# A change to a kernel

A Trainium2 kernel in Tile for eight cores. Each change is traced through the code before it is run; then its result is given, and at the end why.

## The inputs

From the reference program:

~~~python
D_MODEL = 1024
BATCH = 1
SEQ = 1024
DEPTH = 1
SSM_EXPAND = 2
SSM_D_INNER = SSM_EXPAND * D_MODEL
SSM_HEAD_DIM = 64
SSM_HEADS = SSM_D_INNER // SSM_HEAD_DIM
SSM_GROUPS = 8
SSM_STATE = 128
SSM_CONV = 4
SSM_CHUNK = 256
SSM_XBC = SSM_D_INNER + 2 * SSM_GROUPS * SSM_STATE
SC_WIDTH = D_MODEL
SC_CONV = 3
D_IN_PROJ = SSM_D_INNER + SSM_XBC + SSM_HEADS + 4 * SC_WIDTH
SPLIT_Z = SSM_D_INNER
SPLIT_XBC = SPLIT_Z + SSM_XBC
SPLIT_DT = SPLIT_XBC + SSM_HEADS
SPLIT_SCB = SPLIT_DT + SC_WIDTH
SPLIT_SCC = SPLIT_SCB + SC_WIDTH
SPLIT_SCX = SPLIT_SCC + SC_WIDTH
N_BRANCH = 2
DN_ALPHA = (2 * DEPTH) ** 0.25
DN_BETA = (8 * DEPTH) ** -0.25
LN_EPS = 1e-5
RMS_EPS = 1e-5
DT_MIN = 1e-3
DT_MAX = 1e-1
kernel_name = "hybrid_ssd_shortconv_gated_merge"
_drawn_inputs = setup_float32
def setup_float32(seed: int = 0) -> dict:
    key = jax.random.key(0)
    ks = jax.random.split(key, 20)
    f32 = jnp.float32
    nrm = lambda k, shape, sc: jax.random.normal(k, shape, f32) * sc
    u_dt = jax.random.uniform(ks[7], (DEPTH, SSM_HEADS), f32)
    dt0 = jnp.exp(u_dt * (math.log(DT_MAX) - math.log(DT_MIN)) + math.log(DT_MIN))
    dt_bias = dt0 + jnp.log(-jnp.expm1(-dt0))
    return {
        "x": nrm(ks[0], (BATCH, SEQ, D_MODEL), 1.0),
        "c": nrm(ks[1], (BATCH, D_MODEL), 1.0),
        "w_mod": nrm(ks[2], (DEPTH, D_MODEL, 3 * D_MODEL), 0.5 * D_MODEL ** -0.5),
        "b_mod": nrm(ks[3], (DEPTH, 3 * D_MODEL), 0.01),
        "w_in": nrm(ks[4], (DEPTH, D_MODEL, D_IN_PROJ), D_MODEL ** -0.5),
        "conv_ssm_w": nrm(ks[5], (DEPTH, SSM_CONV, SSM_XBC), SSM_CONV ** -0.5),
        "conv_ssm_b": nrm(ks[6], (DEPTH, SSM_XBC), 0.01),
        "dt_bias": dt_bias,
        "a_log": jnp.log(jax.random.uniform(ks[8], (DEPTH, SSM_HEADS), f32, 1.0, 16.0)),
        "d_skip": 1.0 + nrm(ks[9], (DEPTH, SSM_HEADS), 0.1),
        "ssm_norm_w": 1.0 + nrm(ks[10], (DEPTH, SSM_D_INNER), 0.1),
        "conv_sc_w": nrm(ks[11], (DEPTH, SC_CONV, SC_WIDTH), SC_CONV ** -0.5),
        "w_branch_a": nrm(ks[12], (DEPTH, SSM_D_INNER, D_MODEL), DN_BETA * SSM_D_INNER ** -0.5),
        "w_branch_b": nrm(ks[13], (DEPTH, SC_WIDTH, D_MODEL), DN_BETA * SC_WIDTH ** -0.5),
        "w_gate": nrm(ks[14], (DEPTH, D_MODEL, N_BRANCH * D_MODEL), D_MODEL ** -0.5),
        "b_gate": nrm(ks[15], (DEPTH, N_BRANCH * D_MODEL), 0.01),
        "w_out": nrm(ks[16], (DEPTH, D_MODEL, D_MODEL), DN_BETA * D_MODEL ** -0.5),
        "ln_g": 1.0 + nrm(ks[17], (DEPTH, D_MODEL), 0.1),
        "ln_b": nrm(ks[18], (DEPTH, D_MODEL), 0.01),
    }
def setup_float32(seed=0):
    import zlib
    import numpy as np
    out = dict(_drawn_inputs(seed))
    spreads = {}
    factors = {'b_mod': 8.0,
     'conv_ssm_b': 8.0,
     'd_skip': 8.0,
     'ssm_norm_w': 6.386,
     'b_gate': 30.065,
     'ln_b': 5.848}
    for name, (base, spread) in spreads.items():
        noise = np.random.default_rng([zlib.crc32(name.encode()), seed]).standard_normal(out[name].shape)
        drawn = base * np.exp(spread * noise) if base else spread * noise
        out[name] = __import__('jax').numpy.asarray(drawn.astype(out[name].dtype))
    for name, factor in factors.items():
        out[name] = (out[name] * factor).astype(out[name].dtype)
    return out
def setup_inputs():
    return {k: jnp.asarray(v).astype(jnp.bfloat16) for k, v in setup_float32(0).items()}
~~~

## The kernel

This version passes the check below. Lines that stand in the diff are not repeated here, as marked.

~~~python
from concourse import mybir
import concourse.bass as bass
from concourse.libnrt import logical_to_physical_core_id, PhysicalAddress, get_fabric
A = mybir.AluOpType
AF = mybir.ActivationFunctionType
BF = mybir.dt.bfloat16
F32 = mybir.dt.float32
I32 = mybir.dt.int32
AX = mybir.AxisListType
SP = mybir.EngineType.SP
POOL = mybir.EngineType.Pool
ALPHA = 2.0 ** 0.25
ALLC = ("core_a", "core_b", "hbm")
def input_shard_spec():
    return {
        "c": (None, ALLC),
        "w_mod": (None, ALLC, None),
        "dt_bias": (None, ALLC),
        "a_log": (None, ALLC),
        "d_skip": (None, ALLC),
        "ssm_norm_w": (None, ALLC),
        "conv_sc_w": (None, None, ALLC),
    }
def core_address(logical, node):
    return PhysicalAddress.from_phys(
        logical_to_physical_core_id(logical, node, trn_type="TRN2"), node_id=node)
def route_mask(a, b):
    return get_fabric().get_dma_mask(a.rid, int(a.se_id), b.rid, int(b.se_id))
def kernel(tc, ins, outs):
    nc = tc.nc
    groups = [list(range(8))]
    V, S, P, T, SY = nc.vector, nc.scalar, nc.gpsimd, nc.tensor, nc.sync
    def after(a, b, sync=True):
        kind = mybir.DependencyClass.Sync if sync else mybir.DependencyClass.NoSync
        tc.add_manual_dep(a.ins, b.ins.name, mybir.DependencyInfo(kind, mybir.DependencyReason.DATA))
# ... lines 36 to 42 stand in the diff
            return wp.tile(shape, dt, name=name, tag=name, bufs=bufs)
        def ps(tag, shape, dt=F32):
            return pp.tile(shape, dt, name="p_" + tag, tag=tag, bufs={"mm": 3, "tr": 2, "cs": 2, "y": 1}[tag])
        modall = keep("modall", [128, 8, 16], F32)
        gatall = keep("gatall", [128, 8, 8], F32)
        ub = keep("ub", [128, 2, 8, 512])
        uT = [ub[:, h] for h in range(2)]
        yrecv = [keep(f"yrecv{h}", [128, 8, 192]) for h in range(2)]
# ... lines 51 to 57 stand in the diff
            def broadcast(slot, out, src, **kw):
                inc = cc.remote_dma_broadcast_einops(out, src, remote_sem=cc.sems[slot], **kw)
                cc.wait_inc(cc.sems[slot], inc, acquire=[out])
            gather_all = dict(repeat="R p f -> S p R f")
            wmod = wo[:, 0:3, :].rearrange("p a b -> p (a b)")
            xo = keep("xo", [128, 1024])
            ccol = keep("ccol", [128, 1])
# ... lines 65 to 72 stand in the diff
            win_d = ins["w_in"][0].rearrange("(k p) n -> p k n", p=128)
# ... lines 74 to 82 stand in the diff
            ones = keep("ones", [128, 128])
            P.memset(ones[:], 1.0)
            def select(dst, src, op, step=1):
                P.affine_select(out=dst, in_=src, pattern=[[step, 128]], compare_op=op, fill=0.0,
                                base=0, channel_multiplier=-step)
            select(ident[:], ones[:], A.is_equal)
            warm = keep("warm", [128, 1])
            S.activation(warm[:], ones[:, 0:1], AF.Identity)
            mhalf = keep("mhalf", [128, 4], F32)
            P.memset(mhalf[:], -0.5)
            def rsqrt(v, n):
                y = work("rs_y", [128, 4], F32)
                P.tensor_tensor(y[:, 0:n], v, mhalf[:, 0:n], op=A.pow)
                return y[:, 0:n]
            p_mod = ps("cs", [128, 24])
            modv = keep("modv", [128, 24], F32)
            for j in range(16):
# ... lines 100 to 119 stand in the diff
            st = keep("ln_st", [128, 12], F32)
            mv = keep("ln_mv", [128, 2], F32)
            for q in range(2):
                V.bn_stats(st[:, 6 * q:6 * q + 6], xo[:, 512 * q:512 * q + 512])
            V.bn_aggr(mv[:], st[:])
            V.tensor_scalar(mv[:, 1:2], mv[:, 1:2], 1e-5, None, op0=A.add)
            r = rsqrt(mv[:, 1:2], 1)
            xn = keep("xn", [128, 1024])
            for q in range(2):
                V.tensor_scalar(xn[:, 512 * q:512 * q + 512], xo[:, 512 * q:512 * q + 512], mv[:, 0:1], r,
                                op0=A.subtract, op1=A.mult)
# ... lines 131 to 141 stand in the diff
            usend = keep("usend", [128, 2, 8, 64])
            for k in range(8):
                src = pts[k % 2][:, k // 2, :].rearrange("p (h t) -> p h t", h=2)
                if k % 2 == 0:
                    last_u = V.tensor_scalar(usend[:, :, k, :], src, ss_[:, 8 + k:9 + k], ss_[:, k:k + 1],
                                             op0=A.mult, op1=A.add)
                else:
                    last_us = S.activation(usend[:, :, k, :], src, AF.Identity, scale=ss_[:, 8 + k:9 + k],
                                 bias=ss_[:, k:k + 1])
# ... lines 151 to 165 stand in the diff
                SY.dma_start(out=wb[:, 2 * q:2 * q + 2, :], in_=wbd[:, 2 * q:2 * q + 2, :])
            wad = ins["w_branch_a"][0].rearrange("(k p) n -> p k n", p=128)
            for q in range(4):
                SY.dma_start(out=wa_lo[:, 2 * q:2 * q + 2, :], in_=wad[:, 2 * q:2 * q + 2, :])
            lng = keep("lng", [128, 512])
            lnb = keep("lnb", [128, 512])
            for c in range(2):
# ... lines 173 to 204 stand in the diff
                p = ps("mm", [128, 512])
                for k in range(8):
                    T.matmul(p[:], w[:, k, :], uv[h][:, :, k, :], start=k == 0, stop=k == 7)
                return p
            def conv_x(t, h):
                p = proj(wx[t], h)
                if h:
                    P.tensor_copy(raw[t][:, 0:3], raw[t][:, 512:515])
                S.activation(raw[t][:, 3:515], p[:], AF.Copy)
# ... lines 214 to 359 stand in the diff
                    S.activation(ysend[h][:, :, c, :], pt[:, c, :].rearrange("p (s t) -> p s t", t=64),
                                 AF.Copy, scale=nrm[:, c:c + 1])
# ... lines 362 to 392 stand in the diff
            V.tensor_reduce(gat[:], gatall[:].rearrange("p r f -> p f r"), axis=AX.X, op=A.add)
            V.tensor_tensor(gat[:], gat[:], col2[:, 16:24], op=A.add)
            gbc = xn
            for c in range(2):
                pgb = ps("mm", [128, 4, 128])
                for k in range(4):
                    dg = work("dg", [128, 128])
                    V.tensor_scalar(dg[:], ident[:], gat[:, 4 * c + k:4 * c + k + 1], None, op0=A.mult)
                    T.matmul(pgb[:, k, :], ones[:], dg[:], start=True, stop=True)
                S.activation(gbc[:, 512 * c:512 * c + 512], pgb[:].rearrange("p a b -> p (a b)"), AF.Copy,
                             scale=0.5 / ALPHA)
            for k in range(8):
                (V if k < 4 else P).tensor_tensor(wo[:, k, :], wo[:, k, :], gbc[:], op=A.mult)
            pair = keep("pair", [128, 128], F32)
            P.memset(pair[:], 0.0)
# ... lines 408 to 423 stand in the diff
                po = ps("y", [128, 512])
                for c in range(2):
                    T.matmul(po[64 * c:64 * c + 64, :], ident[:, ts], xo[:, 512 * c:512 * c + 512],
                             start=True, stop=False)
                pb = ps("mm", [128, 8, 64])
                for m in range(8):
                    for r in range(8):
                        T.matmul(pb[:, m, :], wb[:, r, 128 * m:128 * m + 128], yr[:, r, 2, :],
                                 start=r == 0, stop=r == 7)
                mb = work("mb", [128, 8, 64])
                V.scalar_tensor_tensor(mb[:], th[:, 8:16, ts], 1.0, pb[:], op0=A.add, op1=A.mult)
                pa = ps("mm", [128, 8, 64])
                for m in range(8):
                    for k in range(16):
                        T.matmul(pa[:, m, :], (wa_lo if k < 8 else wa_hi)[:, k % 8, 128 * m:128 * m + 128], yr[:, k // 2, k % 2, :],
                                 start=k == 0, stop=k == 15)
                ma = work("ma", [128, 8, 64])
                V.scalar_tensor_tensor(ma[:], th[:, 0:8, ts], 1.0, pa[:], op0=A.add, op1=A.mult)
                mx = work("mx", [128, 8, 64])
                V.tensor_tensor(mx[:], ma[:], mb[:], op=A.add)
                for k in range(8):
                    for c in range(2):
# ... lines 446 to 454 stand in the diff
                ms = work("oms", [128, 2], F32)
                V.tensor_copy(ms[:], pst[:])
                var = work("ovar", [128, 1], F32)
# ... lines 458 to 467 stand in the diff
                recv = cg.sems[h]
                for arm in tc.SwitchCoreId([POOL]):
                    node = arm.node_id_4
                    r = arm.logical % 8
                    base = arm.logical - r
                    root = core_address(base, node)
                    cg.remote_dma(fin[h][:, r, :], ot[:], remote_sem=recv, pid=root.pnc, routing_id=root.rid,
                                  dma_engine_mask=route_mask(arm.pa, root))
                    if r == 0:
                        total = sum(bin(route_mask(core_address(base + q, node), root)).count("1")
                                    for q in range(8))
                        cg.wait_inc(recv, total, acquire=[fin[h]])
                od = outs[0][0].rearrange("(h r t) (c f) -> h c t r f", h=2, r=8, c=2)
                for c in range(2):
                    SY.dma_start(out=od[h, c], in_=fin[h][64 * c:64 * c + 64, :, :])
        with tc.collective(replica_groups=groups, shared_outs=fin, sems=2, stream="gather") as cg:
            for h in range(2):
                store(cg, h, merge(h))
~~~

## The check

Each version is built for the chip and then run in the instruction-level simulator with its race detector on. The run must end, and the outputs must be finite and agree with the reference within bounds. A version can fail by a data race, a semaphore race, a deadlock, NaN or inf, wrong values, a read of memory that it has not written, or a refusal by the build. The simulator fills memory that was never written with NaN and refuses most reads of bytes that still belong to an earlier tile. Tile gives a tile its slot at its first write; tiles of one tag take their slots in the order in which the code first writes them, while other ready work may be reordered; a deadlock over slots is found when the kernel is built.

## Change 1, to the kernel above

~~~diff
--- before.py
+++ after.py
@@ -36,7 +36,7 @@
     with tc.sbuf_pool(name="keep", bufs=1) as kp, \
             tc.sbuf_pool(name="work", bufs=2) as wp, \
             tc.psum_pool(name="ps", bufs=1) as pp, \
-            tc.manual_schedule(engines={SP}):
+            tc.manual_schedule():
         def keep(name, shape, dt=BF):
             return kp.tile(shape, dt, name=name)
         def work(name, shape, dt=BF, bufs=2):
@@ -51,7 +51,7 @@
         wa_lo = keep("wa_lo", [128, 8, 1024])
         wa_hi = ub[:].rearrange("p h r f -> p (h r f)").rearrange("p (k n) -> p k n", k=8)
         wo = keep("wo", [128, 8, 1024])
-        win = keep("win", [128, 10240])
+        win = keep("win", [128, 10272])
         fin = [win[:, 4096 * h:4096 * h + 4096].rearrange("p (r f) -> p r f", r=8) for h in range(2)]
         shared = [modall[:], gatall[:]] + uT + [t[:] for t in yrecv]
         with tc.collective(replica_groups=groups, shared_outs=shared, sems=6) as cc:
@@ -65,8 +65,9 @@
             S.dma_start(out=wmod[:, 0:1024], in_=ins["w_mod"][0, :, 0:1024])
             S.dma_start(out=ccol[:], in_=ins["c"].rearrange("o p -> p o"))
             S.dma_start(out=wmod[:, 1024:2048], in_=ins["w_mod"][0, :, 1024:2048])
-            rows2 = keep("rows2", [24, 128])
-            S.dma_start(out=rows2[:], in_=ins["b_mod"][0].rearrange("(k f) -> k f", f=128))
+            rows2 = keep("rows2", [40, 128])
+            S.dma_start(out=rows2[0:24, :], in_=ins["b_mod"][0].rearrange("(k f) -> k f", f=128))
+            S.dma_start(out=rows2[24:40, :], in_=ins["b_gate"][0].rearrange("(k f) -> k f", f=128))
             pid = SY.partition_id()
             for h in range(2):
                 SY.dma_start(out=xo[64 * h:64 * h + 64, :], in_=ins["x"][0, bass.ds(pid * 64 + 512 * h, 64), :])
@@ -74,9 +75,9 @@
             def load_win(off, base, n):
                 t = win[:, off:off + 8 * n].rearrange("p (k n) -> p k n", k=8)
                 return t, SY.dma_start(out=t, in_=win_d[:, :, bass.ds(pid * n + base, n)])
-            w_xs, _ = load_win(0, 2048, 256)
-            w_dt = keep("w_dt", [128, 8, 4])
-            SY.dma_start(out=w_dt[:], in_=win_d[:, :, bass.ds(pid * 4 + 6144, 4)])
+            w_z = win[:, 8192:10272].rearrange("p (k n) -> p k n", k=8)
+            SY.dma_start(out=w_z[:, :, 0:256], in_=win_d[:, :, bass.ds(pid * 256, 256)])
+            SY.dma_start(out=w_z[:, :, 256:260], in_=win_d[:, :, bass.ds(pid * 4 + 6144, 4)])
             ident = keep("ident", [128, 128])
             triu = keep("triu", [128, 128])
             slow = keep("slow", [128, 128])
@@ -100,20 +101,14 @@
                 T.matmul(p_mod[:, j:j + 1], wmod[:, 128 * j:128 * j + 128], ccol[:], start=True, stop=True)
             modv_i = V.tensor_copy(modv[:, 0:16], p_mod[:, 0:16])
             broadcast(0, modall[:], modv[:, 0:16], **gather_all)
-            w_B, ld = load_win(2048, 4096, 128)
-            after(ld, modv_i)
-            rows = keep("rows", [41, 128])
-            cw, cbi = ins["conv_ssm_w"][0], ins["conv_ssm_b"][0]
-            for t in range(2):
-                SY.dma_start(out=rows[4 * t:4 * t + 4, :], in_=cw[:, bass.ds(pid * 256 + 128 * t, 128)])
-            SY.dma_start(out=rows[8:12, :], in_=cw[:, bass.ds(pid * 128 + 2048, 128)])
-            SY.dma_start(out=rows[12:16, :], in_=cw[:, bass.ds(pid * 128 + 3072, 128)])
-            SY.dma_start(out=rows[16:18, :], in_=cbi[bass.ds(pid * 256, 256)].rearrange("(k f) -> k f", f=128))
-            SY.dma_start(out=rows[18:19, :], in_=cbi[bass.ds(pid * 128 + 2048, 128)].unsqueeze(0))
-            SY.dma_start(out=rows[19:20, :], in_=cbi[bass.ds(pid * 128 + 3072, 128)].unsqueeze(0))
-            SY.dma_start(out=rows[20:36, :], in_=ins["b_gate"][0].rearrange("(k f) -> k f", f=128))
-            SY.dma_start(out=rows[36:39, :], in_=ins["conv_sc_w"][0])
-            SY.dma_start(out=rows[39:41, :], in_=ins["ssm_norm_w"][0].rearrange("(k f) -> k f", f=128))
+            wg = keep("wg", [128, 8, 2048])
+            wgd = ins["w_gate"][0].rearrange("(k p) n -> p k n", p=128)
+            def load_wg(q, width=256):
+                return SY.dma_start(out=wg[:, :, width * q:width * q + width],
+                                    in_=wgd[:, :, width * q:width * q + width])
+            after(load_wg(0), modv_i)
+            load_wg(1)
+            w_xs, _ = load_win(0, 2048, 256)
             hv = keep("hv", [128, 12])
             for q, nm in enumerate(("dt_bias", "a_log", "d_skip")):
                 SY.dma_start(out=hv[:, 4 * q:4 * q + 4], in_=ins[nm][0:1, :].broadcast_to([128, 4]))
@@ -131,11 +126,13 @@
             pts = [ps("tr", [128, 4, 128], BF) for _ in range(2)]
             for k in range(8):
                 T.transpose(pts[k % 2][:, k // 2, :], xn[:, 128 * k:128 * k + 128], ident[:])
-            p_r2 = ps("cs", [128, 24], BF)
-            T.transpose(p_r2[:], rows2[:], ident[0:24, 0:24])
-            col2 = keep("col2", [128, 24], F32)
+            p_r2 = ps("cs", [128, 40], BF)
+            T.transpose(p_r2[:], rows2[:], ident[0:40, 0:40])
+            col2 = keep("col2", [128, 40], F32)
             V.tensor_copy(col2[:], p_r2[:])
             V.tensor_scalar(col2[:, 8:16], col2[:, 8:16], 1.0, None, op0=A.add)
+            bgb = keep("bgb", [128, 16])
+            V.tensor_copy(bgb[:], col2[:, 24:40])
             ss_ = keep("ss_", [128, 16], F32)
             V.tensor_reduce(ss_[:], modall[:].rearrange("p r f -> p f r"), axis=AX.X, op=A.add)
             V.tensor_tensor(ss_[:], ss_[:], col2[:, 0:16], op=A.add)
@@ -151,15 +148,25 @@
             for h in range(2):
                 broadcast(1 + h, uT[h], usend[:, h].rearrange("p k t -> p (k t)"), **gather_all)
             uv = [u.rearrange("p r (k t) -> p r k t", t=64) for u in uT]
-            w_C, ld = load_win(3072, 5120, 128)
+            w_B, ld = load_win(2048, 4096, 128)
             after(ld, last_u)
             after(ld, last_us)
-            w_z, _ = load_win(4096, 0, 256)
-            w_sc = [load_win(6144 + 1024 * q, 6176 + 1024 * q, 128)[0] for q in range(4)]
-            wg = keep("wg", [128, 8, 2048])
-            wgd = ins["w_gate"][0].rearrange("(k p) n -> p k n", p=128)
-            for q in range(8):
-                SY.dma_start(out=wg[:, :, 256 * q:256 * q + 256], in_=wgd[:, :, 256 * q:256 * q + 256])
+            rows = keep("rows", [25, 128])
+            cw, cbi = ins["conv_ssm_w"][0], ins["conv_ssm_b"][0]
+            for t in range(2):
+                SY.dma_start(out=rows[4 * t:4 * t + 4, :], in_=cw[:, bass.ds(pid * 256 + 128 * t, 128)])
+            SY.dma_start(out=rows[8:12, :], in_=cw[:, bass.ds(pid * 128 + 2048, 128)])
+            SY.dma_start(out=rows[12:16, :], in_=cw[:, bass.ds(pid * 128 + 3072, 128)])
+            SY.dma_start(out=rows[16:18, :], in_=cbi[bass.ds(pid * 256, 256)].rearrange("(k f) -> k f", f=128))
+            SY.dma_start(out=rows[18:19, :], in_=cbi[bass.ds(pid * 128 + 2048, 128)].unsqueeze(0))
+            SY.dma_start(out=rows[19:20, :], in_=cbi[bass.ds(pid * 128 + 3072, 128)].unsqueeze(0))
+            SY.dma_start(out=rows[20:23, :], in_=ins["conv_sc_w"][0])
+            SY.dma_start(out=rows[23:25, :], in_=ins["ssm_norm_w"][0].rearrange("(k f) -> k f", f=128))
+            w_C, _ = load_win(3072, 5120, 128)
+            w_sc = [load_win(4096 + 1024 * q, 6176 + 1024 * q, 128)[0] for q in range(4)]
+            SY.dma_start(out=wmod[:, 2048:3072], in_=ins["w_mod"][0, :, 2048:3072])
+            for q in range(2, 8):
+                load_wg(q)
             wb = keep("wb", [128, 8, 1024])
             wbd = ins["w_branch_b"][0].rearrange("(k p) n -> p k n", p=128)
             for q in range(4):
@@ -173,32 +180,78 @@
                 cs = slice(512 * c, 512 * c + 512)
                 SY.dma_start(out=lng[64 * c:64 * c + 64, :], in_=ins["ln_g"][0:1, cs].broadcast_to([64, 512]))
                 SY.dma_start(out=lnb[64 * c:64 * c + 64, :], in_=ins["ln_b"][0:1, cs].broadcast_to([64, 512]))
+            th = keep("gth", [128, 16, 128])
+            gate_ps = [None]
+            def gate_tile(m):
+                if m % 4 == 0:
+                    gate_ps[0] = ps("mm", [128, 4, 128])
+                p, q = gate_ps[0], m // 4
+                for k in range(8):
+                    T.matmul(p[:, m % 4, :], wg[:, k, 128 * m:128 * m + 128], usend[:, :, k, :],
+                             start=k == 0, stop=k == 7)
+                if m % 4 == 3:
+                    V.tensor_tensor(p[:], p[:], bgb[:, 4 * q:4 * q + 4].unsqueeze(2).broadcast_to([128, 4, 128]),
+                                    op=A.add)
+                    S.activation(th[:, 4 * q:4 * q + 4, :], p[:], AF.Tanh, scale=0.5)
             select(triu[:], ones[:], A.is_ge)
             select(slow[:], ones[:], A.is_gt, -1)
-            p_rows = ps("cs", [128, 41], BF)
-            T.transpose(p_rows[:], rows[:], ident[0:41, 0:41])
-            col = keep("col", [128, 41], F32)
-            after(V.tensor_copy(col[:], p_rows[:]), last_u, sync=False)
-            scw, nrm = col[:, 36:39], col[:, 39:41]
-            bgb = keep("bgb", [128, 16])
-            V.tensor_copy(bgb[:], col[:, 20:36])
-            cxw = [[col[:, 4 * t + k:4 * t + k + 1] for k in range(4)] for t in range(4)]
-            cxb = [col[:, 16 + t:17 + t] for t in range(4)]
             raw = [keep(f"raw{t}", [128, 515]) for t in range(4)]
             act = [keep(f"act{t}", [128, 1024]) for t in range(4)]
             cx = keep("cx", [128, 1026])
             for t in range(4):
                 P.memset(raw[t][:, 0:3], 0.0)
             P.memset(cx[:, 0:2], 0.0)
+            hvf = keep("hvf", [128, 12], F32)
+            V.tensor_copy(hvf[:], hv[:])
+            ea = keep("ea", [128, 4], F32)
+            S.activation(ea[:], hvf[:, 4:8], AF.Exp)
+            dsk = keep("dsk", [128, 4])
+            V.tensor_copy(dsk[:], hvf[:, 8:12])
+            for m in range(4):
+                gate_tile(m)
+            zg = keep("zg", [128, 8, 256])
+            dtv = keep("dtv", [128, 8, 4], F32)
+            for j in range(8):
+                p = ps("mm", [128, 260])
+                for k in range(8):
+                    for c in range(2):
+                        T.matmul(p[64 * c:64 * c + 64, :], uv[j // 4][:, 2 * (j % 4) + c, k, :], w_z[:, k, :],
+                                 start=k == 0, stop=k == 7)
+                V.tensor_copy(zg[:, j, :], p[:, 0:256])
+                V.tensor_tensor(dtv[:, j, :], p[:, 256:260], hvf[:, 0:4], op=A.add)
+            p_rows = ps("cs", [128, 25], BF)
+            T.transpose(p_rows[:], rows[:], ident[0:25, 0:25])
+            col = keep("col", [128, 25], F32)
+            V.tensor_copy(col[:], p_rows[:])
+            scw, nrm = col[:, 20:23], col[:, 23:25]
+            cxw = [[col[:, 4 * t + k:4 * t + k + 1] for k in range(4)] for t in range(4)]
+            cxb = [col[:, 16 + t:17 + t] for t in range(4)]
+            S.activation(dtv[:], dtv[:], AF.Softplus)
+            am = keep("am", [128, 8, 4])
+            V.scalar_tensor_tensor(am[:], dtv[:], -1.0, ea[:].unsqueeze(1).broadcast_to([128, 8, 4]),
+                                   op0=A.mult, op1=A.mult)
+            dth = keep("dth", [128, 8, 4])
+            V.tensor_copy(dth[:], dtv[:])
+            L = keep("L", [128, 8, 4, 128])
+            edt = keep("edt", [128, 3, 8, 4], F32)
+            tob = keep("tob", [128, 8, 4])
+            def decays():
+                p2 = ps("cs", [128, 3, 8, 4])
+                for q, m in enumerate((triu, ones, slow)):
+                    T.matmul(p2[:, q], m[:], am[:], start=True, stop=True)
+                S.activation(edt[:], p2[:], AF.Exp)
+                V.tensor_copy(tob[:], edt[:, 2])
+            rhs = {}
+            def make_rh(j, eng):
+                rhs[j] = work("rh", [128, 4, 128], bufs=4)
+                eng.tensor_tensor(rhs[j][:], triu[:].unsqueeze(1).broadcast_to([128, 4, 128]),
+                                  am[:, j, :].unsqueeze(2).broadcast_to([128, 4, 128]), op=A.mult)
+            def make_L(j):
+                pseg = ps("cs", [128, 4, 128])
+                T.matmul(pseg[:], slow[:], rhs.pop(j)[:], start=True, stop=True)
+                S.activation(L[:, j], pseg[:], AF.Exp)
             wx = [w_xs[:, :, 0:128], w_xs[:, :, 128:256], w_B, w_C]
-            zg = keep("zg", [128, 8, 256])
             ysend = [keep(f"ysend{h}", [128, 8, 3, 64]) for h in range(2)]
-            silu_gate = []
-            def silu(out, in_):
-                i = S.activation(out, in_, AF.Silu)
-                for g in silu_gate:
-                    after(i, g, sync=False)
-                return i
             def b512(tag="b512", bufs=6):
                 return work(tag, [128, 512], bufs=bufs)
             def proj(w, h):
@@ -214,146 +267,101 @@
                 acc = b512()
                 S.activation(acc[:], p[:], AF.Identity, scale=cxw[t][3], bias=cxb[t])
                 for k in (2, 1, 0):
-                    nxt = b512()
-                    V.scalar_tensor_tensor(nxt[:], raw[t][:, k:k + 512], cxw[t][k], acc[:],
+                    V.scalar_tensor_tensor(acc[:], raw[t][:, k:k + 512], cxw[t][k], acc[:],
                                            op0=A.mult, op1=A.add)
-                    acc = nxt
                 return acc
-            def proj_z(h):
-                for q in range(2):
-                    p = ps("mm", [128, 2, 256])
-                    for i in range(2):
-                        tt = 4 * q + 2 * i
-                        for k in range(8):
-                            for c in range(2):
-                                T.matmul(p[64 * c:64 * c + 64, i, :], uv[h][:, tt + c, k, :], w_z[:, k, :],
-                                         start=k == 0, stop=k == 7)
-                    j = 4 * h + 2 * q
-                    silu(zg[:, j:j + 2, :], p[:])
-            def proj_sc(h):
+            def silu_x(t, h, acc):
+                S.activation(act[t][:, 512 * h:512 * h + 512], acc[:], AF.Silu)
+            def conv_silu_x(t, h):
+                silu_x(t, h, conv_x(t, h))
+            sc = {}
+            def sc_c(h):
+                p = proj(w_sc[1], h)
+                sc["c"] = b512()
+                S.activation(sc["c"][:], p[:], AF.Copy)
+            def sc_x(h):
                 o = 512 * h
-                pc = proj(w_sc[1], h)
-                scc = b512()
-                S.activation(scc[:], pc[:], AF.Copy)
-                px = proj(w_sc[2], h)
-                V.tensor_tensor(cx[:, 2 + o:2 + o + 512], px[:], scc[:], op=A.mult)
-                pg = proj(w_sc[3], h)
-                g1 = b512()
-                silu(g1[:], pg[:])
-                acc = b512()
+                p = proj(w_sc[2], h)
+                V.tensor_tensor(cx[:, 2 + o:2 + o + 512], p[:], sc["c"][:], op=A.mult)
+                acc = sc["v"] = b512()
                 V.tensor_scalar(acc[:], cx[:, o:o + 512], scw[:, 0:1], None, op0=A.mult)
                 for k in range(1, 3):
-                    nxt = b512()
-                    V.scalar_tensor_tensor(nxt[:], cx[:, o + k:o + k + 512], scw[:, k:k + 1], acc[:],
+                    V.scalar_tensor_tensor(acc[:], cx[:, o + k:o + k + 512], scw[:, k:k + 1], acc[:],
                                            op0=A.mult, op1=A.add)
-                    acc = nxt
-                gv = b512()
-                V.tensor_tensor(gv[:], g1[:], acc[:], op=A.mult)
-                pb = proj(w_sc[0], h)
-                V.tensor_tensor(ysend[h][:, :, 2, :], pb[:].rearrange("p (s t) -> p s t", t=64),
-                                gv[:].rearrange("p (s t) -> p s t", t=64), op=A.mult)
-            L = keep("L", [128, 8, 4, 128])
-            def decays():
-                p = ps("cs", [128, 8, 4])
-                for j in range(8):
-                    for k in range(8):
-                        for c in range(2):
-                            T.matmul(p[64 * c:64 * c + 64, j, :], uv[j // 4][:, 2 * (j % 4) + c, k, :], w_dt[:, k, :],
-                                     start=k == 0, stop=k == 7)
-                hvf = keep("hvf", [128, 12], F32)
-                after(V.tensor_copy(hvf[:], hv[:]), last_u, sync=False)
-                dtv = keep("dtv", [128, 8, 4], F32)
-                bc = lambda ap: ap.unsqueeze(1).broadcast_to([128, 8, 4])
-                V.tensor_tensor(dtv[:], p[:], bc(hvf[:, 0:4]), op=A.add)
-                S.activation(dtv[:], dtv[:], AF.Softplus)
-                ea = keep("ea", [128, 4], F32)
-                S.activation(ea[:], hvf[:, 4:8], AF.Exp)
-                am = keep("am", [128, 8, 4])
-                V.scalar_tensor_tensor(am[:], dtv[:], -1.0, bc(ea[:]), op0=A.mult, op1=A.mult)
-                rhs = []
-                for j in range(8):
-                    rh = work("rh", [128, 4, 128], bufs=3)
-                    (P if j in (2, 5, 7) else V).tensor_tensor(
-                        rh[:], triu[:].unsqueeze(1).broadcast_to([128, 4, 128]),
-                        am[:, j, :].unsqueeze(2).broadcast_to([128, 4, 128]), op=A.mult)
-                    pseg = ps("cs", [128, 4, 128])
-                    T.matmul(pseg[:], slow[:], rh[:], start=True, stop=True)
-                    last = S.activation(L[:, j], pseg[:], AF.Exp)
-                    if j == 0:
-                        dth = keep("dth", [128, 8, 4])
-                        V.tensor_copy(dth[:], dtv[:])
-                        dsk = keep("dsk", [128, 4])
-                        V.tensor_copy(dsk[:], hvf[:, 8:12])
-                        p2 = ps("tr", [128, 3, 8, 4])
-                        for q, m in enumerate((triu, ones, slow)):
-                            T.matmul(p2[:, q], m[:], am[:], start=True, stop=True)
-                        edt = keep("edt", [128, 3, 8, 4], F32)
-                        S.activation(edt[:], p2[:], AF.Exp)
-                        tob = keep("tob", [128, 8, 4])
-                        V.tensor_copy(tob[:], edt[:, 2])
-                silu_gate.append(last)
-                return dth, dsk, edt, tob
-            states = [None]
+            def sc_g(h):
+                p = proj(w_sc[3], h)
+                g = b512()
+                S.activation(g[:], p[:], AF.Silu)
+                V.tensor_tensor(sc["v"][:], g[:], sc["v"][:], op=A.mult)
+            def sc_b(h):
+                p = proj(w_sc[0], h)
+                V.tensor_tensor(ysend[h][:, :, 2, :], p[:].rearrange("p (s t) -> p s t", t=64),
+                                sc["v"][:].rearrange("p (s t) -> p s t", t=64), op=A.mult)
+            states = {}
+            prep = {}
             def hb(ap, n=64):
                 return ap.unsqueeze(2).broadcast_to([128, 4, n])
-            def ssd_chunk(j, ybuf, ss, jj):
+            def chunk_in(j):
                 cs = slice(128 * j, 128 * j + 128)
                 ptr = ps("tr", [128, 3, 128], BF)
                 for q, t in enumerate((0, 1, 2)):
                     T.transpose(ptr[:, q, :], act[t][:, cs], ident[:])
+                pcs = ps("cs", [128, 128])
+                T.matmul(pcs[:], act[2][:, cs], act[3][:, cs], start=True, stop=True)
                 xb = work("xb", [128, 3, 128])
                 S.activation(xb[:], ptr[:], AF.Copy)
                 x4 = xb[:, 0:2, :].rearrange("p a (b c) -> p (a b) c", c=64)
+                cbm = work("cbm", [128, 128])
+                V.tensor_tensor(cbm[:], pcs[:], triu[:], op=A.mult)
+                M = work("M", [128, 4, 128])
+                V.tensor_tensor(M[:], L[:, j], cbm[:].unsqueeze(1).broadcast_to([128, 4, 128]), op=A.mult)
                 xdt = work("xdt", [128, 4, 64])
                 V.tensor_tensor(xdt[:], x4, hb(dth[:, j, :]), op=A.mult)
                 xw = work("xw", [128, 4, 64])
                 P.tensor_tensor(xw[:], xdt[:], hb(tob[:, j, :]), op=A.mult)
                 xd = work("xd", [128, 4, 64])
                 P.tensor_tensor(xd[:], x4, hb(dsk[:]), op=A.mult)
-                pcs = ps("cs", [128, 128])
-                T.matmul(pcs[:], act[2][:, cs], act[3][:, cs], start=True, stop=True)
-                cbm = work("cbm", [128, 128])
-                V.tensor_tensor(cbm[:], pcs[:], triu[:], op=A.mult)
-                M = work("M", [128, 4, 128])
-                V.tensor_tensor(M[:], L[:, j], cbm[:].unsqueeze(1).broadcast_to([128, 4, 128]), op=A.mult)
+                prep[j] = xb, xdt, xw, xd, M
+            ybufs = [work("ybuf", [128, 4, 256]) for _ in range(2)]
+            sums = [keep(f"ysum{h}", [128, 4], F32) for h in range(2)]
+            def chunk_out(j):
+                cs = slice(128 * j, 128 * j + 128)
+                xb, xdt, xw, xd, M = prep.pop(j)
                 py = ps("y", [128, 2, 4, 64])
+                if j > 0:
+                    T.matmul(py[:, 1], act[3][:, cs], states[j - 1][:], start=True, stop=True)
+                if j < 7:
+                    psn = ps("cs", [128, 4, 64])
+                    T.matmul(psn[:], xb[:, 2, :], xw[:], start=True, stop=True)
                 for h in range(4):
                     T.matmul(py[:, 0, h, :], M[:, h, :], xdt[:, h, :], start=True, stop=True)
-                y1 = work("y1", [128, 4, 64])
+                if j < 7:
+                    st = states[j] = work("state", [128, 4, 64], bufs=3)
+                    if j > 0:
+                        sd = work("sd", [128, 4, 64], F32, bufs=1)
+                        P.tensor_tensor(sd[:], states[j - 1][:], hb(edt[:, 1, j, :]), op=A.mult)
+                        V.tensor_tensor(st[:], psn[:], sd[:], op=A.add)
+                    else:
+                        V.tensor_copy(st[:], psn[:])
                 if j > 0:
-                    T.matmul(py[:, 1], act[3][:, cs], states[-1][:], start=True, stop=True)
                     y0 = work("y0", [128, 4, 64])
                     V.tensor_tensor(y0[:], py[:, 1], hb(edt[:, 0, j, :]), op=A.mult)
                     P.tensor_tensor(xd[:], y0[:], xd[:], op=A.add)
-                    V.tensor_tensor(y1[:], py[:, 0], xd[:], op=A.add)
-                else:
-                    V.tensor_tensor(y1[:], py[:, 0], xd[:], op=A.add)
-                if j < 7:
-                    psn = ps("cs", [128, 4, 64])
-                    T.matmul(psn[:], xb[:, 2, :], xw[:], start=True, stop=True)
-                    st = work("state", [128, 4, 64], bufs=3)
-                    if j > 0:
-                        sd = work("sd", [128, 4, 64], F32, bufs=1)
-                        P.tensor_tensor(sd[:], states[-1][:], hb(edt[:, 1, j, :]), op=A.mult)
-                        V.tensor_tensor(st[:], psn[:], sd[:], op=A.add)
-                    else:
-                        V.tensor_copy(st[:], psn[:])
-                    states.append(st)
-                V.tensor_tensor(ybuf[:, jj, :], y1[:].rearrange("p a b -> p (a b)"), zg[:, j, :], op=A.mult)
+                y1 = work("y1", [128, 4, 64])
+                V.tensor_tensor(y1[:], py[:, 0], xd[:], op=A.add)
+                yb = ybufs[j // 4][:, j % 4, :]
+                V.tensor_tensor(yb, y1[:].rearrange("p a b -> p (a b)"), zg[:, j, :], op=A.mult)
                 sq = work("sq", [128, 256], bufs=1)
-                S.activation(sq[:], ybuf[:, jj, :], AF.Square, accum_out=ss[:, jj:jj + 1])
-            def ssd(h):
-                ybuf = work("ybuf", [128, 4, 256], bufs=1)
-                ss = work("ss", [128, 4], F32)
-                for jj in range(4):
-                    ssd_chunk(4 * h + jj, ybuf, ss, jj)
+                S.activation(sq[:], yb, AF.Square, accum_out=sums[j // 4][:, j % 4:j % 4 + 1])
+            def half_norm(h):
                 ve = work("ss_e", [128, 4], F32)
-                V.tensor_scalar(ve[:], ss[:], 1.0 / 256, 1e-5, op0=A.mult, op1=A.add)
-                r = rsqrt(ve[:], 4)
+                V.tensor_scalar(ve[:], sums[h][:], 1.0 / 256, 1e-5, op0=A.mult, op1=A.add)
+                return rsqrt(ve[:], 4)
+            def half_out(h, r):
                 pt = ps("tr", [128, 2, 512], BF)
                 for jj in range(4):
                     yn = work("yn", [128, 256])
-                    V.tensor_scalar(yn[:], ybuf[:, jj, :], r[:, jj:jj + 1], None, op0=A.mult)
+                    V.tensor_scalar(yn[:], ybufs[h][:, jj, :], r[:, jj:jj + 1], None, op0=A.mult)
                     for c in range(2):
                         T.transpose(pt[:, c, 128 * jj:128 * jj + 128], yn[:, 128 * c:128 * c + 128], ident[:])
                 for c in range(2):
@@ -362,31 +370,83 @@
             def exchange(h):
                 broadcast(3 + h, yrecv[h][:], ysend[h][:].rearrange("p s c t -> p s (c t)"),
                           rearrange="R P S F -> S P R F")
-            order = (0, 1, 2, 3)
-            dth, dsk, edt, tob = decays()
-            accs = [conv_x(t, 0) for t in order]
-            for t in order:
-                silu(act[t][:, 0:512], accs[t][:])
-            proj_z(0)
-            ssd(0)
-            for t in order:
-                a = conv_x(t, 1)
-                silu(act[t][:, 512:1024], a[:])
-            proj_sc(0)
+            for j, e in enumerate((V, V, P, P)):
+                make_rh(j, e)
+            accs = [conv_x(0, 0)]
+            decays()
+            make_L(0)
+            make_L(1)
+            make_rh(4, V)
+            make_rh(5, V)
+            accs.append(conv_x(1, 0))
+            make_L(2)
+            make_L(3)
+            make_rh(6, P)
+            make_rh(7, P)
+            accs.append(conv_x(2, 0))
+            make_L(4)
+            make_L(5)
+            accs.append(conv_x(3, 0))
+            make_L(6)
+            make_L(7)
+            for t in (2, 3, 0, 1):
+                silu_x(t, 0, accs[t])
+            for q in range(2):
+                S.activation(zg[:, 4 * q:4 * q + 4, :], zg[:, 4 * q:4 * q + 4, :], AF.Silu)
+            conv_silu_x(2, 1)
+            chunk_in(0)
+            gate_tile(4)
+            gate_tile(5)
+            chunk_in(1)
+            conv_silu_x(3, 1)
+            chunk_out(0)
+            gate_tile(6)
+            gate_tile(7)
+            chunk_in(2)
+            conv_silu_x(0, 1)
+            chunk_out(1)
+            gate_tile(8)
+            gate_tile(9)
+            chunk_in(3)
+            conv_silu_x(1, 1)
+            chunk_out(2)
+            gate_tile(10)
+            gate_tile(11)
+            chunk_in(4)
+            sc_c(0)
+            chunk_out(3)
+            r0 = half_norm(0)
+            sc_x(0)
+            chunk_in(5)
+            half_out(0, r0)
+            sc_g(0)
+            chunk_out(4)
+            sc_b(0)
+            chunk_in(6)
+            sc_c(1)
+            chunk_out(5)
             exchange(0)
-            proj_z(1)
-            SY.dma_start(out=wmod[:, 2048:3072], in_=ins["w_mod"][0, :, 2048:3072])
+            sc_x(1)
+            chunk_in(7)
             p_gat = ps("cs", [128, 8])
             for j in range(8):
                 T.matmul(p_gat[:, j:j + 1], wmod[:, 2048 + 128 * j:2176 + 128 * j], ccol[:], start=True, stop=True)
             V.tensor_copy(modv[:, 16:24], p_gat[:])
+            broadcast(5, gatall[:], modv[:, 16:24], **gather_all)
             wod = ins["w_out"][0].rearrange("(k p) n -> p k n", p=128)
             for q in range(4):
                 SY.dma_start(out=wo[:, 2 * q:2 * q + 2, :], in_=wod[:, 2 * q:2 * q + 2, :])
-            proj_sc(1)
+            sc_g(1)
+            chunk_out(6)
+            sc_b(1)
             for q in range(4):
                 SY.dma_start(out=wa_hi[:, 2 * q:2 * q + 2, :], in_=wad[:, 8 + 2 * q:10 + 2 * q, :])
-            ssd(1)
+            gate_tile(12)
+            chunk_out(7)
+            r1 = half_norm(1)
+            for m in (13, 14, 15):
+                gate_tile(m)
+            half_out(1, r1)
             exchange(1)
             broadcast(5, gatall[:], modv[:, 16:24], **gather_all)
             gat = keep("gat", [128, 8], F32)
@@ -408,16 +468,6 @@
             for base in (0, 64, -64):
                 P.affine_select(out=pair[:], in_=pair[:], pattern=[[1, 128]], compare_op=A.not_equal,
                                 fill=1.0 / 1024, base=base, channel_multiplier=-1)
-            th = keep("gth", [128, 16, 128])
-            for q in range(4):
-                p = ps("mm", [128, 4, 128])
-                for m in range(4):
-                    cq = 128 * (4 * q + m)
-                    for k in range(8):
-                        T.matmul(p[:, m, :], wg[:, k, cq:cq + 128], usend[:, :, k, :], start=k == 0, stop=k == 7)
-                V.tensor_tensor(p[:], p[:], bgb[:, 4 * q:4 * q + 4].unsqueeze(2).broadcast_to([128, 4, 128]),
-                                op=A.add)
-                S.activation(th[:, 4 * q:4 * q + 4, :], p[:], AF.Tanh, scale=0.5)
             def merge(h):
                 ts = slice(64 * h, 64 * h + 64)
                 yr = yrecv[h][:].rearrange("p r (c t) -> p r c t", t=64)
@@ -446,9 +496,9 @@
                         T.matmul(po[64 * c:64 * c + 64, :], mx[:, k, :], wo[:, k, 512 * c:512 * c + 512],
                                  start=False, stop=k == 7)
                 st = work("ost", [128, 2], F32)
-                rr = work("o2", [128, 512], bufs=1)
+                rr = b512()
                 V.tensor_scalar(rr[:], po[:], 1.0, 0.0, op0=A.mult, op1=A.add, accum_out=st[:, 0:1])
-                sq = work("osq", [128, 512], bufs=1)
+                sq = b512()
                 S.activation(sq[:], po[:], AF.Square, accum_out=st[:, 1:2])
                 pst = ps("cs", [128, 2])
                 T.matmul(pst[:], pair[:], st[:], start=True, stop=True)
@@ -458,10 +508,10 @@
                 V.scalar_tensor_tensor(var[:], ms[:, 0:1], ms[:, 0:1], ms[:, 1:2], op0=A.mult, op1=A.subtract)
                 V.tensor_scalar(var[:], var[:], -1.0, 1e-5 / ALPHA ** 2, op0=A.mult, op1=A.add)
                 r = rsqrt(var[:], 1)
-                t2 = work("o3", [128, 512], bufs=1)
+                ot = keep(f"ot{h}", [128, 512])
+                t2 = ot
                 V.tensor_scalar(t2[:], po[:], ms[:, 0:1], r, op0=A.subtract, op1=A.mult)
                 V.tensor_tensor(t2[:], t2[:], lng[:], op=A.mult)
-                ot = keep(f"ot{h}", [128, 512])
                 V.tensor_tensor(ot[:], t2[:], lnb[:], op=A.add)
                 return ot
             def store(cg, h, ot):
~~~

### Trace

1. The hunks in the diff's order.
 - `manual_schedule()` now covers every engine, not only SP.
 - `win` grows to 10272 columns; `w_z` moves to 8192:10272 with the dt weights inside it.
 - `rows2` becomes 40 rows with `b_gate`; `rows` shrinks to 25.
 - SP loads are reordered: `w_z` and the first two `wg` loads before `w_xs`, `w_B` behind `last_u`/`last_us`, the last third of `wmod` earlier.
 - `gate_tile` (tag mm, output `th`) replaces the late gate loop.
 - The z and dt projections are fused (mm, [128,260]); `decays`, `make_rh` (rh, 4 bufs) and `make_L` (cs) are split.
 - `sc_*` functions, `chunk_in`/`chunk_out`, `half_norm`/`half_out` and an explicit interleaving are added.
 - `broadcast(5, ...)` is added after `p_gat`; the line after `exchange(1)` stays.
 - In merge, `rr` and `sq` use b512, and `t2 = ot`.

2. Layout of `win`. `w_xs` is 0:2048, `w_B` 2048:3072, `w_C` 3072:4096, `w_sc[q]` 4096+1024q up to 8192, and `w_z` is 8·260 = 2080 columns, 8192:10272. No overlap. `fin` covers 0:8192, so its aliases are xs, B, C and sc, last read by `sc_b(1)`, well before the gather collective.

3. Rows and columns. `rows2[24:40]` takes 2048 values as 16 rows, transposed with `ident[0:40, 0:40]`, and `bgb` copies `col2[:, 24:40]`, the same rows. `col2[:, 16:24]` is still b_mod. In `rows`, 20:23 holds conv_sc_w and 23:25 the norm weight, matching `scw, nrm`. The 25-element bf16 transpose is odd: the Trainium skill's PSUM page says the half-word after it is zeroed, which lies in the tile's own padded bank and is not read.

4. Does `gate_tile(0)` read `wg` before it is loaded? `load_wg(0)` and `load_wg(1)` cover columns 0:512, which are m = 0..3; `load_wg(2..7)` cover the rest and stand before the gate calls in program order. m = 15 reads 1920:2048, loaded by q = 7. All sixteen are called: 0–3, 4–11, 12, 13–15. Each fourth call adds the bias and writes four planes of `th`, so merge reads a complete `th`.

5. Fused z projection. Each p is 260 fp32 = 1040 bytes, one bank. c = 0 and c = 1 write partitions 0–63 and 64–127; their interleaved groups start in different quadrants, so one `start` does not clear the other's bits. `dtv[:, j, :]` takes columns 256:260, loaded from `pid * 4 + 6144`. `hvf` and `ea` are written earlier. `zg` holds raw z until the two in-place Silu calls, which precede `chunk_out(0)`. Legal and ordered.

6. With every engine in program order, can a slot wait on a reader that comes later? Chunk order is in0, in1, out0, in2, out1, in3, out2, in4, out3, in5, out4, in6, out5, in7, out6, out7. With two slots for xb, xdt, xw, xd and M, in(j+2) always follows out(j): in2 after out0, in5 after out3, in7 after out5. Tag rh: 0..3 fill four slots, and 4, 5 follow `make_L(0)`, `make_L(1)`; 6, 7 follow `make_L(2)`, `make_L(3)`. No cycle.

7. PSUM tags. An open gate tile (m = 4 to 7) holds one mm slot while `conv_silu_x(3,1)` takes one more; three exist. In the chunks `py` is the only y tile and out(j−1) has read it before out(j) writes. cs: `p2`, each `pseg`, `pcs`, `psn` and `p_gat` are drained by the instruction written just after their matmuls. tr: `pt` is 2·512 bf16 = 2048 bytes, one bank, used only within `half_out`. b512: four accs, later c, v and g, within six.

8. Data before use. Half-1 activations are all written by `conv_silu_x(1,1)`, before `chunk_in(4)`. `states[3]` is written in out3 and read in out4. `ysend[0]` has planes 0 and 1 from `half_out(0, r0)` and plane 2 from `sc_b(0)`, both before `exchange(0)`; `ysend[1]` is likewise complete before `exchange(1)`. `cx[:, 512:514]`, read by `sc_x(1)`, was written by `sc_x(0)`. `wa_hi` overwrites `ub` only after `sc_b(1)`, the last `uv` read; later gate tiles read `usend`. The in-place conv steps read and write the same element positions.

9. `wmod[:, 2048:3072]` lies in `wo`; it is loaded before `p_gat` reads it, and the `w_out` loads into `wo` come after that read.

10. The doubled slot: `broadcast(5, gatall[:], modv[:, 16:24], ...)` now runs twice on `cc.sems[5]`. Can core B's first wait be met by core A's second increments, with core C's first still missing? Inside `broadcast` the wait follows the send at once. `store` places a `wait_inc` inside `SwitchCoreId([POOL])`, which points to Pool for these waits, and Pool is now in program order. A's second send comes after A's wait for `exchange(1)`. That wait needs B's `exchange(1)` send, which stands on B's Pool queue after B's first wait on slot 5. So no second increment can reach B before B's first wait has passed.

11. Data in `gatall` by the same chain: the second writes carry the same values, land after the first wait, and the sole reader, `V.tensor_reduce(gat[:], gatall[:]...)`, comes after the second wait's acquire. `modv[:, 16:24]` is not rewritten between the sends. Whether the builder accepts a slot used twice is not on the printed lines.

12. Space: `ybuf` adds 2048 bytes, rh 1024, `win` 64 and small columns some more; o2, osq and o3 give back 3072 and `w_dt` 64. Growth is negligible.

13. Merge: `rr` and `sq` take b512 slots long free; `t2 = ot` is elementwise in place. `store(cg, 0)` makes only the root wait on Pool, and no other core waits for the root's reply, so the new Pool order adds no cycle.

14. Forecast: no certain fault is found. The riskiest access is the second slot-5 broadcast, closed by the Pool order through `exchange(1)` and its wait. If that order were not credited, a semaphore race would be the first failure. The forecast is a pass, with that reserve.

Verdict before the run: it passes the check (chance of passing: 62 in 100).

### Result

The version failed with a data race.

~~~text
concourse.bass_interp.WorkerRaceCondition: Worker process crashed during simulation: 1 (exit code 1), 3 (exit code 1), 4 (exit code 1), 5 (exit code 1), 6 (exit code 1), 7 (exit code 1), 8 (exit code 1)
Worker 1 raised bass_rust.RaceCondition: Multi-core race on gatall_106: prior op issued by core 5, current op issued by core 5 (detected on core 0)
WRITE(gatall_106) without proper synchronization with prior op WRITE(gatall_106) that updates collective_5_88 to 10, but this WRITE only waited on collective_5_88 >= 0.
Prior Instruction I-1096 :  PL RemoteDMABroadcastHostgenTriggerAnt wait:S[DVE_88]>=132 out=[dt.float32@gatall_106_set:[[64, 128], [1, 64]]] in=[dt.float32@modv_141_set+16:[[24, 128], [1, 8]]] contiguous_bytes=32 remote_sem=106 remote_sem_name=collective_5_88 local_sem_update=SyncUpdate(sync_type='semaphore', id=122, ant_name='DMAHOSTGEN1_88', update_mode='sem-add-imm', update_value=16, update_reg=None) src_stride_d=0 src_stride_i=262144 src_stride_j=0 dst_stride_s=32 dst_stride_i=262144 dst_stride_j=0 dim_i=128 dim_j=1 dst_shared=False cce=0 cce_dtype=0 replica_group_size=8 port_peer_only=Fals [cut]
Current Instruction I-1222 :  PL RemoteDMABroadcastHostgenTriggerAnt wait:S[DMAHOSTGEN1_88]>=32 out=[dt.float32@gatall_106_set:[[64, 128], [1, 64]]] in=[dt.float32@modv_141_set+16:[[24, 128], [1, 8]]] contiguous_bytes=32 remote_sem=106 remote_sem_name=collective_5_88 local_sem_update=SyncUpdate(sync_type='semaphore', id=124, ant_name='DMAHOSTGEN3_88', update_mode='sem-add-imm', update_value=16, update_reg=None) src_stride_d=0 src_stride_i=262144 src_stride_j=0 dst_stride_s=32 dst_stride_i=262144 dst_stride_j=0 dim_i=128 dim_j=1 dst_shared=False cce=0 cce_dtype=0 replica_group_size=8 port_peer_ [cut]
Prior Instruction Traceback:
File "kernel.py", line 435, in kernel
broadcast(5, gatall[:], modv[:, 16:24], **gather_all)
File "kernel.py", line 59, in broadcast
inc = cc.remote_dma_broadcast_einops(out, src, remote_sem=cc.sems[slot], **kw)
~~~

## Trying a fix

Core 5 writes `gatall` on core 0 twice. The prior write, I-1096, raises `collective_5_88` to 10; the current one, I-1222, waited for that semaphore only at >= 0. Its printed wait is `DMAHOSTGEN1_88` >= 32; the rest is cut. The traceback puts I-1096 at the early `broadcast(5, ...)`, so I-1222 is the one kept after `exchange(1)`. Step 10 orders the pair by Pool waits, but `cc.wait_inc` executes nothing and holds no engine. The change's added early line set this off. A repair must leave one gather on slot 5. `modv[:, 16:24]` is final at the early send, which the change wants, so the late line goes. Slots 0 to 4 are each used once.

~~~diff
--- before.py
+++ after.py
@@ -449,5 +449,4 @@
             half_out(1, r1)
             exchange(1)
-            broadcast(5, gatall[:], modv[:, 16:24], **gather_all)
             gat = keep("gat", [128, 8], F32)
             V.tensor_reduce(gat[:], gatall[:].rearrange("p r f -> p f r"), axis=AX.X, op=A.add)
~~~

With one send per core, eight senders add 2 each, `gatall` receives every slice once, and `V.tensor_reduce(gat[:], ...)` waits for 16. No write remains that could meet an earlier one on slot 5. No tile or byte is added. The risk is a fault behind the stop: `merge` with its b512 tiles, the in-place `ot`, and the gather into `fin` over `win` had perhaps not run. Their printed lines look ordered, so a pass is likely. Chance of passing: 85 in 100.

The patched version passed the check.

The pass confirms that the doubled send alone stopped the version and that the hunks behind it pass this check; none was tested alone, nor was it run on a chip. The patch cures the fault and gives up only a redundant send. "A repair must leave one gather on slot 5" is too strong: `block_collective=True` on the wait in `broadcast`, which serves both slot 5 and `exchange(1)`, would make step 10's chain through `exchange(1)` real (not run).

## Why change 1 failed

The deciding rule is a settled fact about the tools: a plain `cc.wait_inc` executes nothing and holds no engine; it orders this core's later accesses to its `acquire=` buffers. `exchange(1)` acquires `yrecv[1]`, whose readers stand in `merge`. Before the change one send wrote each slice, so no second write needed an order.

On a chip only the checker objects: `modv[:, 16:24]` is not rewritten between the sends, so both writes carry equal bytes in either order (not run).

The trace in hindsight. Step 10 went wrong. It singled out the doubled slot, then closed it with "the wait follows the send at once" and "points to Pool for these waits". The printed helper is `cc.wait_inc(cc.sems[slot], inc, acquire=[out])`, with no `block_collective=True`, so the chain has no wait to stand on.

Step 11 covered the data with the same chain. Its "land after the first wait" is false, though its remark that the values are equal is right.

Step 13's "makes only the root wait on Pool" fails likewise: it is the read of `fin` that waits. The patched version passes with those lines as they were.

Step 14 ranked the right place first but called it closed, and named a semaphore race in case it was not; the report is a data race. Step 7 is inexact on tag cs: `pcs` is read only after the `xb` copy, and `psn` only after the four `py` matmuls, not by the instruction written just after. Both are still read before the next cs tile is written, so its conclusion stands.

To carry over. When a change repeats a push broadcast into the same buffer, look for a wait that holds the second send until the first has landed in each receiver. A plain `wait_inc` with `acquire=` orders later accesses of those buffers by the waiting core and executes nothing itself, so it does not hold a send that touches none of them.
